# A change to a kernel

A Trainium2 kernel in Tile. Each change is traced through the code before it is run; then its result is given, and at the end why.

## The inputs

From the reference program:

~~~python
D_MODEL = 1024
BATCH = 1
SEQ = 512
DEPTH = 2
N_MIXERS = 2
N_META = 16
N_HEADS = 8
HEAD_DIM = D_MODEL // (2 * N_HEADS)
V_DIM = 2 * HEAD_DIM
CONV_WIDTH = 3
CONV_GROUPS = 8
D_FF = 4 * D_MODEL
Q_BLOCK = 128
RMS_EPS = 1e-6
N_ATTN_LAYERS = (DEPTH + 1) // 2
N_CONV_LAYERS = DEPTH // 2
DEPTH_2 = 1
CHUNK = 64
D_MIX = D_MODEL
D_POOL = D_MIX // 2
POOL_WINDOWS = (2, 4, 8, 16)
N_POOL_GROUPS = len(POOL_WINDOWS)
POOL_GROUP = D_POOL // N_POOL_GROUPS
D_RWKV = D_MIX - D_POOL
RWKV_HEAD = 64
N_RWKV_HEADS = D_RWKV // RWKV_HEAD
DECAY_LORA = 64
AAA_LORA = 64
D_SHIFT = 3 * D_RWKV + DECAY_LORA + AAA_LORA
D_IN = 2 * D_POOL + D_SHIFT + D_RWKV
NORM_EPS = 1e-6
GN_EPS = 64e-5
_drawn_inputs = setup_inputs
def setup_inputs(seed=0):
    out = dict(first_inputs(seed))
    for name, value in second_inputs(seed + 1).items():
        if name != "x":
            out[name + "_2"] = value
    return out
def setup_inputs(seed=0):
    import zlib
    import numpy as np
    out = dict(_drawn_inputs(seed))
    spreads = {}
    factors = {'pool_scale_2': 7.931,
     'a0_2': 6.386,
     'k_k_2': 21.71,
     'k_a_2': 3.415,
     'gn_gain_2': 6.109,
     'gn_bias_2': 28.195}
    for name, (base, spread) in spreads.items():
        noise = np.random.default_rng([zlib.crc32(name.encode()), seed]).standard_normal(out[name].shape)
        drawn = base * np.exp(spread * noise) if base else spread * noise
        out[name] = __import__('jax').numpy.asarray(drawn.astype(out[name].dtype))
    for name, factor in factors.items():
        out[name] = (out[name] * factor).astype(out[name].dtype)
    return out
~~~

## The kernel

This version passes the check below. Parts that the changes do not touch are left out, as marked.

~~~python
import math
from contextlib import ExitStack
import numpy as np
import concourse.bacc as bacc
import concourse.bass as bass
import concourse.tile as tile
from concourse import bass_utils, mybir
F32 = mybir.dt.float32
F32R = mybir.dt.float32r
I32 = mybir.dt.int32
AF = mybir.ActivationFunctionType
ALU = mybir.AluOpType
P = 128
D = 1024
KT = D // P
SEQ = 512
META = 16
L = SEQ + META
HEADS = 8
DFF = 4096
LO = 14
# ... lines 22 to 29 stand in the diff
    j = np.arange(L, dtype=np.float32)
    dist = p[:, None] - (j[None, :] - 400.0)
    bias = np.where(dist >= 0, -dist, NEG).astype(np.float32)
    q = np.arange(LO, META, dtype=np.float32)
    k = np.arange(META, dtype=np.float32)
    dm = q[:, None] - k[None, :]
    slopes = np.exp2(-8.0 * np.arange(1, HEADS + 1, dtype=np.float32) / HEADS)
    mb = np.where(dm >= 0, 0.0, NEG)[:, None, None, :] - slopes[None, :, None, None] * np.maximum(dm, 0.0)[:, None, None, :]
    mb = np.broadcast_to(mb, (2, HEADS, 2, META)).astype(np.float32)
    blk = np.kron(np.eye(2), np.ones((64, 64))).astype(np.float32)
    up = np.triu(np.ones((64, 64)), 0)
    strict = np.triu(np.ones((64, 64)), 1)
    mask = np.stack([np.tile(np.hstack(m), (2, 1)) for m in ((strict, up), (up, strict))], 1)
    reset = np.ones((P, 256))
    reset[:, ::64] = 0.0
    cnt = np.minimum(np.arange(1, 17)[None, :], np.array([2, 4, 8, 16])[:, None])
    return {
# ... lines 47 to 52 left out
        "c_meta": np.ascontiguousarray(mb).reshape(2, HEADS, 2, META),
    }
def slope(h):
    return float(2.0 ** (-8.0 * (h + 1) / HEADS))
class Net:
# ... lines 58 to 65 left out
    def show(self, name, ap):
        if self.dbg is not None and name in self.dbg:
            self.nc.sync.dma_start(out=self.dbg[name], in_=ap)
    def ps(self, shape, name, tag="mm"):
        return self.psum.tile(shape, F32, tag=tag, name=name, bufs=self.pbufs[tag])
    def spawn(self, gen, delay=0.0):
        task = [self.now + delay, gen]
        self.tasks.append(task)
        return task
    def tick(self, cost):
        self.now += cost
        for task in list(self.tasks):
            while task in self.tasks and task[0] <= self.now:
# ... lines 79 to 83 left out
    def join(self, *tasks):
        while any(t in self.tasks for t in tasks):
            self.tick(0.5)
    def weights(self, src, row, col, kt=KT, n=256, aside=0):
        nc = self.nc
        self.nw += 1
        v = lambda t: t.rearrange("p (k n) -> p k n", k=kt)
        raw = v(self.wp.tile([P, 2048], F32, tag="raw", name=f"raw{self.nw}", bufs=2))
        hi = v(self.wp.tile([P, 2048], F32R, tag="wh", name=f"wh{self.nw}"))
        lo = v(self.wp.tile([P, 2048], F32R, tag="wl", name=f"wl{self.nw}"))
        nc.sync.dma_start(out=raw, in_=src[row:row + P * kt, col:col + n].rearrange("(k p) c -> p k c", p=P))
        for j in range(4):
            s = slice(kt // 4 * j, kt // 4 * (j + 1))
            nc.scalar.copy(hi[:, s], raw[:, s])
            (nc.gpsimd if j < aside else nc.vector).tensor_tensor(lo[:, s], raw[:, s], hi[:, s].bitcast(F32), op=ALU.subtract)
        return hi, lo
    def gemm(self, out, w, wcol, x, cols, kx=None, kt=KT):
        wh, wl = w
        n = 0
        get = kx or (lambda t, k: t[:, k, cols[0]:cols[0] + cols[1]])
# ... lines 104 to 110 left out
    def rsqrt(self, v, shape, name):
        nc = self.nc
        y = self.tiny.tile(shape, F32, tag="ry", name=f"ry_{name}")
        t = self.tiny.tile(shape, F32, tag="rt", name=f"rt_{name}")
        c = 0.375
        nc.vector.tensor_scalar(y.bitcast(I32), v.bitcast(I32), -0.5, float(0x5F1FFFF9), op0=ALU.mult, op1=ALU.add)
        nc.vector.tensor_tensor(t, y, y, op=ALU.mult)
        nc.vector.scalar_tensor_tensor(t, t, -0.703952253 * c, v, op0=ALU.mult, op1=ALU.mult)
        nc.vector.scalar_tensor_tensor(y, t, 0.703952253 * 2.38924456 * c, y, op0=ALU.add, op1=ALU.mult)
        nc.vector.tensor_tensor(t, y, y, op=ALU.mult)
        nc.vector.scalar_tensor_tensor(t, t, 1.0 / c ** 2, v, op0=ALU.mult, op1=ALU.mult)
        nc.vector.scalar_tensor_tensor(t, t, -10.0 / 3.0, t, op0=ALU.add, op1=ALU.mult)
        nc.vector.scalar_tensor_tensor(y, t, 5.0, y, op0=ALU.add, op1=ALU.mult)
        return y
    def mean_eps(self, ps, shape, n, eps, name, tag="rv"):
        v = self.tiny.tile(shape, F32, tag=tag, name=f"rv_{name}")
        self.nc.vector.tensor_scalar(v, ps, 1.0 / n, eps, op0=ALU.mult, op1=ALU.add)
        return v
    def diag(self, f, ln, n, name):
        nc = self.nc
        out = []
        for i in range(n):
            dg = self.tiny.tile([P, P], F32, tag="dg", name=f"dg_{name}{i}")
            nc.vector.tensor_scalar(dg[:ln, :ln], self.ident[:ln, :ln], f[:ln, i:i + 1], None, op0=ALU.mult)
            out.append(dg)
# ... lines 136 to 139 left out
    def wait(self, st, i):
        while i not in st["ready"]:
            self.tick(0.5)
    def stat(self, acc, n, name):
        ln = {258: 86, 256: 128}[n]
        nt = n // ln
        ps = self.ps([P, 4], f"st_{name}", "at")
# ... lines 147 to 149 left out
    def setup(self):
        nc, a = self.nc, self.a
        c = self.const
        self.ident = c.tile([P, P], F32, name="ident")
        self.ones = c.tile([P, P], F32, name="ones")
        nc.scalar.dma_start(out=self.ident, in_=a["c_ident"])
# ... lines 156 to 158 left out
        at = 64
        nc.scalar.dma_start(out=rows[:at, :], in_=a["norm_g"].rearrange("l n (k p) -> (l n k) p", p=P))
        self.col["norm_g"] = 0
        self.vecA = c.tile([P, at], F32, name="vecA")
        ps = self.ps([P, P], "vps")
        nc.tensor.transpose(ps[:, :at], rows[:at, :], self.ident[:at, :at])
        nc.vector.tensor_copy(self.vecA[:, :at], ps[:, :at])
        self.hres = self.act.tile([P, KT, NC], F32, name="hres")
        self.xh = self.act.tile([P, KT, L], F32R, name="xh")
        self.xl = self.act.tile([P, KT, L], F32R, name="xl")
        self.m = self.act.tile([P, KT, NC], F32, name="m")
        self.rB = self.act.tile([P, L], F32, name="rB")
    def setup_rest(self):
# ... lines 172 to 174 left out
        at = 0
        for n in ("subln_g", "norm_gain_2", "pool_scale_2", "shift_mu_2", "w0_2", "a0_2", "k_k_2", "k_a_2", "r_k_2", "gn_gain_2", "gn_bias_2", "conv_w"):
            ap = a[n].rearrange("l h k -> l (h k)") if n == "r_k_2" else a[n]
            ap = ap.rearrange("l n (k p) -> (l n k) p" if n == "conv_w" else "l (k p) -> (l k) p", p=P)
            nc.sync.dma_start(out=rows[at:at + ap.shape[0], :], in_=ap)
            self.col[n] = at
            at += ap.shape[0]
        self.vecB = c.tile([P, P], F32, name="vecB")
        ps = self.ps([P, P], "vpsB")
        nc.tensor.transpose(ps[:, :at], rows[:at, :], self.ident[:at, :at])
        nc.vector.tensor_copy(self.vecB[:, :at], ps[:, :at])
        dv = lambda n, src, s1, s2: nc.vector.tensor_scalar(self.tile4(n), self.vB(src, 0, 4), s1, s2, op0=ALU.mult, op1=ALU.add)
# ... lines 187 to 194 left out
        self.sm = self.ca.tile([2, HEADS, 2, META], F32, name="sm", bufs=1)
        nc.sync.dma_start(out=self.sm, in_=a["c_meta"])
# ... lines 197 to 200 left out
        sm = c.tile([P, 2], F32, name="lamsm")
        nc.vector.tensor_reduce(sm, pr, axis=mybir.AxisListType.X, op=ALU.add)
        nc.scalar.activation(sm, sm, AF.Exp)
        self.lam = self.ca.tile([P, 1], F32, name="lamv")
        nc.vector.scalar_tensor_tensor(self.lam, sm[:, 0:1], LAM_INIT, sm[:, 1:2], op0=ALU.add, op1=ALU.subtract)
        self.sg = c.tile([P, 1], F32, name="sg")
        j = self.col["subln_g"]
        nc.vector.tensor_scalar(self.sg, self.vecB[:, j:j + 1], -math.sqrt(P) * (1.0 - LAM_INIT), None, op0=ALU.mult)
# ... lines 209 to 211 left out
    def vB(self, n, k0, k1=None):
        j = self.col[n] + k0
        return self.vecB[:, j:j + 1] if k1 is None else self.vecB[:, j:j + k1 - k0]
    def g(self, layer, n, k):
        j = self.col["norm_g"] + (layer * 4 + n) * KT + k
        return self.vecA[:, j:j + 1]
    def gk(self, layer, n, k0, k1):
        j = self.col["norm_g"] + (layer * 4 + n) * KT
        return self.vecA[:, j + k0:j + k1]
    def load(self, pool):
        nc, a = self.nc, self.a
        self.ss = self.tiny.tile([P, 5], F32, name="ss0", tag="ss0", bufs=1)
        nc.vector.memset(self.ss, 1.0)
        self.xt = {}
        self.vm = pool.tile([META, HEADS, P], F32, name="vm", bufs=1)
        self.xt[4] = self.vm.rearrange("p a b -> p (a b)")
        nc.sync.dma_start(out=self.xt[4][:META, :], in_=a["meta_tokens"])
# ... lines 229 to 234 left out
    def load_tile(self, pool, i):
        nc = self.nc
        n = META if i == 4 else P
        c0 = 0 if i == 4 else META + P * i
        xt = self.xt[i]
        for k0 in (0, 4):
            ps = self.ps([P, 4, P], f"xps{i}{k0}", "at")
            for k in range(4):
                nc.tensor.transpose(ps[:, k, :n], xt[:n, P * (k0 + k):P * (k0 + k + 1)], self.ident[:n, :n])
            xg = pool.tile([P, 4, P], F32, tag="aT", name=f"xg{i}{k0}", bufs=3)
            nc.vector.tensor_tensor(
                xg[:, :, :n], ps[:, :, :n], self.gk(0, 0, k0, k0 + 4).unsqueeze(2).to_broadcast([P, 4, n]), op=ALU.mult
            )
            hi = self.xh[:, k0:k0 + 4, c0:c0 + n]
            nc.scalar.copy(hi, xg[:, :, :n])
            nc.vector.tensor_tensor(self.xl[:, k0:k0 + 4, c0:c0 + n], xg[:, :, :n], hi.bitcast(F32), op=ALU.subtract)
            h0 = max(c0, LO)
            nc.scalar.copy(self.hres[:, k0:k0 + 4, h0 - LO:c0 + n - LO], ps[:, :, h0 - c0:n])
    def load_stat(self, pool, parts):
        nc = self.nc
        for i in parts:
            n = META if i == 4 else P
            xt = self.xt[i][:n, :]
            nc.scalar.activation(xt, xt, AF.Square, accum_out=self.ss[:n, i:i + 1])
        a, b = min(parts), max(parts) + 1
        v = self.mean_eps(self.ss[:, a:b], [P, b - a], D, EPS, f"x{a}")
        r = self.rsqrt(v, [P, b - a], f"x{a}")
        ps = self.ps([P, 512], f"rB{a}", "at")
        if a == 4:
            self.spread(ps, self.diag(r[:META], META, 1, f"x{a}"), META)
            nc.scalar.copy(self.rB[:, :META], ps[:, :META])
        else:
            n = P * (b - a)
            self.spread(ps, self.diag(r, P, b - a, f"x{a}"), P)
            nc.scalar.copy(self.rB[:, META + P * a:META + P * a + n], ps[:, :n])
    def attention(self, halves):
        with self.phase("attn") as pool:
            self.ca = pool
            self.setup()
            self.ready, self.vt, self.parked, self.done = set(), {}, [], 0
            self.spawn(self.head_steps(pool))
# ... lines 276 to 289 stand in the diff
        X = (self.xh, self.xl)
        w_in = self.a["w_in"][0]
        t = lambda n, h, bufs=2, dt=F32R: pool.tile([P, L], dt, tag=n, name=f"{n}_{h}", bufs=bufs)
        self.opnd = {}
        ws = {}
        def block(h, which, f, i):
            c0, n = ((0, 272), (272, 256))[i]
            if which == 1:
                c0, n = ((LO, 258), (272, 256))[i]
            ps = self.ps([P, 512], f"qkv{which}{h}{i}")
            self.gemm(ps[:, :n], ws[which], P * (h % 2), X, (c0, n))
            if h == 0 and which == 0:
                if i == 0:
                    self.load_stat(pool, (4,))
                self.load_stat(pool, (2 * i, 2 * i + 1))
            s = slice(c0, c0 + n)
            if which == 1:
# ... lines 307 to 309 left out
        def done(h, which, f):
            half = lambda c: (slice(64 * c, 64 * c + 64), slice(64 - 64 * c, 128 - 64 * c))
            if which == 0:
                ks, kl = [t(f"ks{c}", h) for c in range(2)], t("kl", h)
                for c in range(2):
                    s, o = half(c)
                    nc.scalar.copy(ks[c][s, :], f[s, :])
# ... lines 317 to 319 left out
            elif which == 1:
                qs = [t(f"qs{c}", h) for c in range(2)]
                for c in range(2):
                    s, o = half(c)
                    nc.scalar.copy(qs[c][s, LO:], f[s, LO:])
                    nc.vector.tensor_tensor(qs[c][o, LO:], f[s, LO:], qs[c][s, LO:].bitcast(F32), op=ALU.subtract)
                self.opnd[h][0] = qs
                self.ready.add(h)
            else:
                self.spawn(self.values(pool, h, f), 1.0)
        for which in range(3):
            ws[which] = self.weights(w_in, 0, (D, 0, 2 * D)[which])
# ... lines 332 to 342 left out
        for g in range(2, HEADS, 2):
            for which in range(3):
                ws[which] = self.weights(w_in, 0, (D, 0, 2 * D)[which] + 128 * g)
            order = ((0, 0), (0, 1), (0, 2), (1, 0), (1, 1), (1, 2)) if g not in VO else ((0, 0), (0, 1), (1, 0), (1, 1), (0, 2), (1, 2))
# ... lines 347 to 352 left out
    def values(self, pool, h, vf):
        nc = self.nc
        vt = pool.tile([P, 4, P], F32, tag="vt", name=f"vt{h}")
        ps = self.ps([P, 4, P], f"vtp{h}", "at")
        for i in range(4):
            nc.tensor.transpose(ps[:, i, :], vf[:, META + P * i:META + P * (i + 1)], self.ident)
        nc.scalar.copy(vt, ps)
        ps = self.ps([P, 4, P], f"vmp{h}", "at")
        nc.tensor.transpose(ps[:META, 0, :], vf[:, :META], self.ident)
        nc.vector.tensor_copy(self.vm[:, h, :], ps[:META, 0, :])
        self.vt[h] = vt
        return
        yield
    def scores(self, out, c, h, q0, nq, k0, nk):
        nc = self.nc
        qs, ks, kl = self.opnd[h]
        s = slice(64 * c, 64 * c + 64)
        nc.tensor.matmul(out, qs[c][:, q0:q0 + nq], ks[c][:, k0:k0 + nk], start=True, stop=False)
        nc.tensor.matmul(out, qs[c][s, q0:q0 + nq], kl[s, k0:k0 + nk], start=False, stop=True)
    def head_steps(self, pool):
        self.ab, self.amT, self.e, self.aT, self.o, self.l0 = {}, {}, {}, {}, {}, {}
        n = 0
        while n < 4 * HEADS + 2:
            h, i = divmod(n, 4)
            if h < HEADS and i == 0:
                while h not in self.ready:
                    yield -1.0
                self.head_begin(pool, h)
            if h < HEADS:
                yield from self.step_scores(pool, h, i)
            if n >= 1 and n - 1 < 4 * HEADS:
                self.step_transpose(pool, *divmod(n - 1, 4))
            yield -self.pace / 4
            if n >= 2:
                while (n - 2) // 4 not in self.vt:
# ... lines 388 to 391 left out
    def head_begin(self, pool, h):
# ... lines 393 to 395 left out
        for c in range(2):
            ps = self.ps([2, META], f"psm{h}{c}", "at")
            self.scores(ps, c, h, LO, 2, 0, META)
            nc.vector.tensor_tensor(self.sm[:, h, c, :], ps, self.sm[:, h, c, :], op=ALU.add)
        self.amT[h] = pool.tile([META, 4, P], F32, tag="amT", name=f"amT{h}", bufs=1)
    def step_scores(self, pool, h, i):
        nc = self.nc
        n = META + P * (i + 1)
        e = []
        mx = self.tiny.tile([P, 2], F32, tag="mx", name=f"mx{h}{i}")
# ... lines 406 to 408 left out
        for c in range(2):
            s = pool.tile([P, L], F32, tag=f"s{c}", name=f"s{h}{i}{c}")
            at = 0
            for w in ([n] if n <= 512 else [272, 256]):
                ps = self.ps([P, 512], f"sc{h}{i}{c}{at}", "at")
                self.scores(ps[:, :w], c, h, META + P * i, P, at, w)
                nc.vector.tensor_tensor_reduce(
                    out=s[:, at:at + w], in0=ps[:, :w], in1=self.ab[h][:, L - n + at:L - n + at + w], scale=-1.0,
                    scalar=(3.0e38 if at == 0 else mx[:, c:c + 1]), op0=ALU.add, op1=ALU.min, accum_out=mx[:, c:c + 1],
                )
                at += w
            nc.scalar.activation(
                s[:, :n], s[:, :n], AF.Exp, bias=mx[:, c:c + 1], scale=-1.0, accum_out=l[c]
            )
            e.append(s)
# ... lines 424 to 429 left out
    def step_transpose(self, pool, h, i):
        nc = self.nc
        e = self.e.pop((h, i))
        ps = self.ps([P, 4, P], f"aT{h}{i}", "at")
        pm = ps if i < 3 else self.ps([P, 4, P], f"am{h}{i}", "at")
        for j in range(i + 1):
            nc.tensor.transpose(ps[:, j, :], e[:, META + P * j:META + P * (j + 1)], self.ident)
        nc.tensor.transpose(pm[:META, 3, :], e[:, :META], self.ident)
        aT = pool.tile([P, 4, P], F32, tag="aT", name=f"aTs{h}{i}", bufs=3)
        nc.scalar.copy(aT[:, :i + 1, :], ps[:, :i + 1, :])
        nc.vector.tensor_copy(self.amT[h][:, i, :], pm[:META, 3, :])
        self.aT[h, i] = aT
    def step_value(self, pool, h, i):
# ... lines 443 to 445 left out
        o, aT, vt = self.o[h][:, i, :], self.aT.pop((h, i)), self.vt[h]
        nc.tensor.matmul(o, self.amT[h][:, i, :], self.vm[:, h, :], start=True, stop=False)
        for j in range(i + 1):
            nc.tensor.matmul(o, aT[:, j, :], vt[:, j, :], start=False, stop=(j == i))
        if i == 3:
            self.spawn(self.subln(pool, self.o.pop(h), h))
    def subln(self, pool, o, h):
        nc = self.nc
        ss = self.tiny.tile([P, 4], F32, tag="oss", name=f"oss{h}")
        sq = pool.tile([P, P], F32, tag="osq", name=f"osq{h}", bufs=1)
        for i in range(4):
            nc.scalar.activation(sq, o[:, i, :], AF.Square, accum_out=ss[:, i:i + 1])
        v = self.tiny.tile([P, 4], F32, tag="rv", name=f"rv_o{h}")
        l0 = self.l0.pop(h)
        nc.vector.scalar_tensor_tensor(v, l0, EPS * P, l0, op0=ALU.mult, op1=ALU.mult)
        nc.vector.tensor_tensor(v, v, ss, op=ALU.add)
        r = self.rsqrt(v, [P, 4], f"o{h}")
        on = pool.tile([P, 4, P], F32, tag="aT", name=f"on{h}", bufs=3)
        nc.vector.tensor_tensor(on, o, r.unsqueeze(2).to_broadcast([P, 4, P]), op=ALU.mult)
        yield 5.0
        ps = self.ps([P, 4, P], f"oT{h}", "at")
        for i in range(4):
            nc.tensor.transpose(ps[:, i, :], on[:, i, :], self.ident)
        src = ps.rearrange("p a b -> p (a b)")
        if self.parked is None:
            self.split(src, h, slice(2, NC), self.sg)
        else:
            nc.scalar.activation(self.m[:, h, 2:], src, AF.Identity, scale=self.sg)
            self.parked.append(h)
        self.done += 1
    def split(self, src, k, cols, scale):
        nc = self.nc
        hi = self.xh[:, k, cols]
        nc.scalar.activation(hi, src, AF.Identity, scale=scale)
        nc.vector.scalar_tensor_tensor(self.xl[:, k, cols], src, scale, hi.bitcast(F32), op0=ALU.mult, op1=ALU.subtract)
    def to_input(self, h, cols):
        nc = self.nc
# ... lines 483 to 496 stand in the diff
        nc.vector.tensor_reduce(l, s, axis=mybir.AxisListType.X, op=ALU.add)
# ... lines 498 to 533 stand in the diff
                ps = self.ps([P, 512], f"t{self.nw}_{c}{i}{j}")
                n = halves[i][1]
                self.gemm(ps[:, :n], w, P * j, x, halves[i])
                evac(ps[:, :n], 2 * c + j, i)
        for c in range(T0):
            w = self.weights(src, 0, 256 * c)
            for i in range(2):
                do(w, c, i)
        ws = {c: self.weights(src, 0, 256 * c, aside=W1) for c in range(T0, 4)}
        for i in range(2):
            for c in range(T0, 4):
                do(ws[c], c, i)
            self.end_half(st, i)
    def end_half(self, st, i):
        st["task"][i] = self.spawn(self.finish(st, i), 2.0)
    def begin(self, pool, halves, post, nxt, pre, fold=None):
        self.ns = getattr(self, "ns", 0) + 1
        st = {"id": f"s{self.ns}", "pool": pool, "halves": halves, "post": post, "next": nxt, "pre": pre, "fold": fold, "acc": {}, "out": {}, "task": {}, "ready": set()}
        return st
    def square_in(self, st, ap, d, i, key="acc", add=None):
        nc = self.nc
        n = st["halves"][i][1]
        if d == 0:
            st[key][i] = self.np.tile([P, 258], F32, tag=f"acc{i}", name=f"{key}{i}_{self.nw}", bufs=1)
            nc.scalar.activation(st[key][i][:, :n], ap, AF.Square)
        else:
            sq = self.np.tile([P, 258], F32, tag="sq", name=f"sq{key}{i}{d}_{self.nw}", bufs=2)
            nc.scalar.activation(sq[:, :n], ap, AF.Square)
            (add or nc.vector).tensor_tensor(st[key][i][:, :n], st[key][i][:, :n], sq[:, :n], op=ALU.add)
    def finish(self, st, i):
        nc = self.nc
        c0, n = st["halves"][i]
        cs = slice(c0, c0 + n)
        nm = f"{st['id']}_{i}"
        ps, ln, nt = self.stat(st["acc"][i], n, nm)
        sh = [ln, nt]
        if st["fold"]:
# ... lines 571 to 575 left out
            nc.vector.tensor_scalar(v, v, EPS, None, op0=ALU.add)
            r = self.rsqrt(v, sh, nm)
            nc.vector.tensor_tensor(r, r, c, op=ALU.mult)
        else:
            r = self.rsqrt(self.mean_eps(ps, sh, D, EPS, nm), sh, nm)
        dg = self.diag(r, ln, nt, nm)
        yield Y1[i]
        fb = self.ps([P, 512], f"fb_{nm}", "at")
        self.spread(fb, dg, ln)
        st["h2"] = st.get("h2", {})
        for d in range(KT):
# ... lines 587 to 589 left out
            (nc.gpsimd if d in HP[i] else nc.vector).tensor_tensor(h, h, t[:, :n], op=ALU.add)
            self.split(h, d, cs, st["next"](d))
# ... lines 592 to 594 left out
        if not SQ:
            for d in range(KT):
                self.square_in(st, self.hres[:, d, cs], d, i, "h2", nc.gpsimd)
        st["ready"].add(i)
        yield Y3
        ps, ln, nt = self.stat(st["h2"][i], n, "p" + nm)
        v = self.mean_eps(ps, [ln, nt], D, EPS, "p" + nm)
# ... lines 602 to 605 left out
        else:
            dg = self.diag(self.rsqrt(v, [ln, nt], "p" + nm), ln, nt, "p" + nm)
            yield Y4
            fb = self.ps([P, 512], f"pb_{nm}", "at")
            self.spread(fb, dg, ln)
            nc.scalar.copy(self.rB[:, cs], fb[:, :n])
    def put(self, ps, d, i, st):
        c0, n = st["halves"][i]
        self.nc.scalar.copy(self.m[:, d, c0:c0 + n], ps)
        self.square_in(st, ps, d, i)
    def attn_out(self, pool, halves, meta):
        nc = self.nc
        st = self.begin(pool, halves, lambda d: self.g(0, 1, d), lambda d: self.g(0, 2, d), "c")
        src = self.a["w_out"][0]
        def do(part, w, d, i):
            c0, n = halves[i]
            ps = self.ps([P, 512], f"ao{part}{d}{i}")
            kx = lambda t, k: t[:, 4 * part + k, c0:c0 + n]
            self.gemm(ps[:, :n], w, P * (d % 4), (self.xh, self.xl), None, kx, 4)
            m = self.m[:, d, c0:c0 + n]
            if part == 0:
                nc.scalar.copy(m, ps[:, :n])
            else:
                nc.vector.tensor_tensor(m, ps[:, :n], m, op=ALU.add)
                self.square_in(st, m, d, i)
# ... lines 631 to 648 stand in the diff
        fold = prev["out"]
        wu, wd = self.a["w_up"][layer], self.a["w_down"][layer]
        X = (self.xh, self.xl)
        st = self.begin(pool, halves, lambda d: self.g(layer, 3, d), nxt, pre, fold)
        at = {}
        def up(w, f, i):
            c0, n = halves[i]
            if f not in at:
                at[f] = tuple(pool.tile([P, NC], F32R, tag=t, name=f"{t}{layer}_{f}", bufs=10) for t in ("ah", "al"))
            ps = self.ps([P, 512], f"u{layer}_{f}{i}")
            self.gemm(ps[:, :n], w, P * (f % 2), X, halves[i])
            r = pool.tile([P, 258], F32, tag="ur", name=f"ur{layer}_{f}{i}", bufs=2)
            s = pool.tile([P, 258], F32, tag="us", name=f"us{layer}_{f}{i}", bufs=2)
            nc.scalar.activation(r[:, :n], ps[:, :n], AF.Relu)
            nc.vector.scalar_tensor_tensor(s[:, :n], ps[:, :n], 0.0, r[:, :n], op0=ALU.max, op1=ALU.mult)
            hi = at[f][0][:, c0:c0 + n]
            nc.scalar.copy(hi, s[:, :n])
            nc.vector.tensor_tensor(at[f][1][:, c0:c0 + n], s[:, :n], hi.bitcast(F32), op=ALU.subtract)
        def ups(f0, f1):
            for f in range(f0, f1, 2):
                w = self.weights(wu, 0, P * f)
# ... lines 670 to 672 left out
        def down(g, c, w, i):
            c0, n = halves[i]
            for j in range(2):
                d = 2 * c + j
                ps = self.ps([P, 512], f"d{layer}_{g}{d}{i}")
                kx = lambda t, k: at[8 * g + k][t][:, c0:c0 + n]
                self.gemm(ps[:, :n], w, P * j, (0, 1), None, kx)
                m = self.m[:, d, c0:c0 + n]
                if g == 0:
                    nc.scalar.copy(m, ps[:, :n])
                else:
                    nc.vector.tensor_tensor(m, ps[:, :n], m, op=ALU.add)
                    if g == 3:
                        self.square_in(st, m, d, i)
        ws = [self.weights(wu, 0, 256 * c, aside=W2) for c in range(H0)]
        for i in range(2):
            self.wait(prev, i)
            for f in range(2 * H0):
                up(ws[f // 2], f, i)
        ups(2 * H0, 10)
        for g in range(3):
            for c in range(4):
                w = self.weights(wd, D * g, 256 * c)
# ... lines 696 to 698 left out
        for c in range(T0):
            w = self.weights(wd, D * 3, 256 * c)
            for i in range(2):
                down(3, c, w, i)
        ws = {c: self.weights(wd, D * 3, 256 * c, aside=W1) for c in range(T0, 4)}
        for i in range(2):
            for c in range(T0, 4):
                down(3, c, ws[c], i)
            self.end_half(st, i)
        return st
    def conv(self, pool, hin, hout, prev):
        nc = self.nc
        w_in = self.a["w_in"][1]
        X = (self.xh, self.xl)
        byh = pool.tile([P, KT, SEQ], F32R, name="byh", bufs=1)
        byl = pool.tile([P, KT, SEQ], F32R, name="byl", bufs=1)
        r2 = pool.tile([P, NC], F32, name="r2", bufs=1)
        rB = self.rB
        cw = lambda j, d: self.vB("conv_w", KT * j + d)
        uc = {}
        def half(ws, p, i):
# ... lines 720 to 724 left out
            def out(which, d):
                ps = self.ps([P, 512], f"c{which}{d}{i}", "o" if p == 0 and which == 0 else "mm")
                self.gemm(ps[:, :n], ws[which], P * (d % 2), X, hin[i])
# ... lines 728 to 731 left out
            def gated(d):
                if i == 0:
                    uc[d] = pool.tile([P, NC], F32, tag="uc", name=f"uc{d}", bufs=4)
                nc.vector.tensor_tensor(uc[d][:, c0:c0 + n], pu[d][:, :n], cs[d][:, :n], op=ALU.mult)
            ds = (2 * p, 2 * p + 1)
            if p == 0:
# ... lines 738 to 741 left out
                self.join(prev["task"][i])
# ... lines 743 to 753 left out
            for j in range(2):
                d = 2 * p + j
                ps = self.ps([P, 512], f"cb{d}{i}")
                self.gemm(ps[:, :on], ws[2], P * j, X, hout[i])
                y = pool.tile([P, 256], F32, tag="cy", name=f"cy{d}{i}", bufs=2)
                nc.scalar.activation(y, uc[d][:, o0:o0 + on], AF.Identity, scale=cw(2, d))
                for s in (1, 2):
                    nc.vector.scalar_tensor_tensor(y, uc[d][:, o0 - s:o0 - s + on], cw(2 - s, d), y, op0=ALU.mult, op1=ALU.add)
# ... lines 762 to 765 left out
                nc.scalar.copy(hi, b)
                nc.vector.tensor_tensor(byl[:, d, o0 - 2:o0 - 2 + on], b, hi.bitcast(F32), op=ALU.subtract)
        for p in range(4):
            ws = [self.weights(w_in, 0, D * j + 256 * p, aside=W2 if p == 0 else 0) for j in (1, 2, 0)]
            for i in range(2):
                half(ws, p, i)
        st = self.begin(pool, hout, lambda d: self.g(1, 1, d), lambda d: self.g(1, 2, d), "c")
        self.tail(self.a["w_out"][1], (byh, byl), [(c - 2, n) for c, n in hout], lambda ps, d, i: self.put(ps, d, i, st), st)
        return st
    def phase(self, name, bufs=2, **kw):
        return self.tc.tile_pool(name=name, bufs=bufs, reuse_waits="tile", **kw)
    def block1(self):
        ha, hb = [(0, 258), (258, 256)], [(2, 256), (258, 256)]
        self.pbufs = {"mm": 3, "at": 3, "o": 2}
        self.pace = PACE
# ... lines 781 to 794 left out
    def head(self, st):
        ws = [self.weights(self.a["w_in_2"][0], 0, 1024 + 512 * j, aside=W2) for j in range(3)]
        for i in range(2):
            self.wait(st, i)
            c0, n = st["halves"][i]
# ... lines 800 to 803 left out
            for t in range(6):
                ps.append(self.ps([P, 512], f"zh{i}{t}", "o" if t < 2 else "mm"))
                self.gemm(ps[t][:, :n], ws[t // 2], P * (t % 2), (self.xh, self.xl), (c0, n))
                if t == HD:
                    self.join(st["task"][i])
# ... lines 809 to 812 left out
class Mixer:
    HALVES = [(2, 256), (258, 256)]
    E = [slice(0, 64), slice(64, 128)]
# ... lines 816 to 818 left out
    def slot(self, tag, shape, name, size=None):
        n = int(np.prod(shape[1:]))
        t = (self.brief if tag == "BK" else self.pool).tile([P, size or n], F32, tag=tag, name=name, bufs=1)[:, :n]
        if len(shape) == 2:
            return t
        names = "abcd"[: len(shape) - 1]
        return t.rearrange(f"p ({' '.join(names)}) -> p {' '.join(names)}", **dict(zip(names, shape[1:])))
    def two(self, tag, shape, name):
        if tag in self.BIG:
            assert len(shape) == 2
            return self.g4[:, self.BIG.index(tag), :shape[1]]
        return self.slot(tag, shape, name, 528)
    def one(self, tag, shape, name):
        return self.slot(tag, shape, name, 260)
    def consts(self, pool):
        nc, a = self.nc, self.a
        t = lambda n, shape: pool.tile(shape, F32, name=n, bufs=1)
        self.blk, self.mask, self.reset = t("blk", [P, P]), t("mask", [P, 2, P]), t("reset", [P, 256])
        self.inv, self.lora = t("inv", [P, 4, 16]), t("lora", [P, 512])
        for dst, src in (
            (self.blk, a["c_blk"]), (self.mask.rearrange("p a b -> p (a b)"), a["c_mask"]), (self.reset, a["c_reset"]),
            (self.inv.rearrange("p a b -> p (a b)"), a["c_inv"]), (self.lora[:64], a["w_up_2"][0]), (self.lora[64:], a["a_up_2"][0]),
        ):
            nc.scalar.dma_start(out=dst, in_=src)
        self.center = t("center", [P, P])
        nc.vector.scalar_tensor_tensor(self.center, self.blk, -1.0 / 64, self.net.ident, op0=ALU.mult, op1=ALU.add)
        self.mu1 = t("mu1", [P, 13])
        nc.vector.tensor_scalar(self.mu1, self.net.vB("shift_mu_2", 0, 13), -1.0, 1.0, op0=ALU.mult, op1=ALU.add)
        self.sel = self.blk[:, 0:P:64]
    def weights(self, src, row, col, n):
        nc, net = self.nc, self.net
        net.nw += 1
        v = lambda t: t[:, :4 * n].rearrange("p (k n) -> p k n", k=4)
        raw = v(self.wp.tile([P, 512], F32, tag="raw", name=f"raw{net.nw}", bufs=2))
        hi = v(self.wp.tile([P, 512], F32R, tag="wh", name=f"wh{net.nw}", bufs=3))
        lo = v(self.wp.tile([P, 512], F32R, tag="wl", name=f"wl{net.nw}", bufs=3))
        nc.sync.dma_start(out=raw, in_=src[row:row + 512, col:col + n].rearrange("(k p) c -> p k c", p=P))
        nc.scalar.copy(hi, raw)
        (nc.gpsimd if net.nw % 8 < self.share else nc.vector).tensor_tensor(lo, raw, hi.bitcast(F32), op=ALU.subtract)
        return hi, lo
    def project(self, col, out, mid=None):
        nc, net = self.nc, self.net
        ps = [net.ps([P, 512], f"z{col}_{i}") for i in range(2)]
        for j in range(2):
            wh, wl = self.weights(self.a["w_in_2"][0], 512 * j, col, P)
# ... lines 864 to 880 left out
    def shift(self, i, z):
# ... lines 882 to 884 left out
        nc.scalar.activation(d, z[:, :SEQ], AF.Identity, scale=self.net.vB("shift_mu_2", i))
        nc.vector.scalar_tensor_tensor(z[:, 1:], z[:, 1:], self.mu1[:, i:i + 1], d, op0=ALU.mult, op1=ALU.add)
        return z[:, 1:]
    def operands(self):
        t = lambda n, shape: self.pool.tile(shape, F32, name=n, bufs=1)
# ... lines 890 to 907 left out
    def values(self, q, v):
        nc, net = self.nc, self.net
        ps = net.ps([P, 4, P], f"vT{q}", "pr")
        for t in range(4):
            nc.tensor.matmul(ps[:, t, :], v[:, P * t:P * (t + 1)], self.center, start=True, stop=True)
        for par in range(2):
            src = ps[64 * par:64 * par + 64]
            nc.scalar.copy(self.V[64:, par::2, q, :], src[:, :, :64])
            nc.scalar.copy(self.V[:64, par::2, q, :], src[:, :, 64:])
    def keys(self, q, k):
        nc, net = self.nc, self.net
        ps = net.ps([P, 4, 2], f"ks{q}", "pr")
        for hf in range(2):
            sq = self.one("tmp", [P, 256], f"ksq{q}{hf}")
# ... lines 922 to 927 left out
    def decay(self, q, hf, r, k, v, wa, rk):
# ... lines 929 to 943 left out
        nc.scalar.activation(tg, tg, AF.Identity, bias=1.0)
# ... lines 945 to 948 left out
        nc.scalar.activation(Ei, G, AF.Exp, scale=cc)
        nc.gpsimd.tensor_copy(self.pc[:, q, cs], E[:, :, 64])
        ws = []
# ... lines 952 to 956 left out
        nc.scalar.activation(k2, ta, AF.Identity, scale=d4("ka1"), bias=d4("ka2"))
# ... lines 958 to 970 left out
        ps = net.ps([P, 512], f"bo{nm}", "pr")
# ... lines 972 to 1019 left out
        ps = net.ps([P, 4, P], f"BT{nm}", "ys")
# ... lines 1021 to 1076 left out
    def recur(self):
# ... lines 1078 to 1083 left out
        for c in range(8):
# ... lines 1085 to 1093 left out
            nc.scalar.copy(x, xs)
            if c < 7:
                nxt = self.state(c + 1)
                pre = self.one(("E", "Ei")[odd], [P, 4, 64], f"pre{c}")
                for h, e in zip(E, range(2)):
                    nc.gpsimd.tensor_tensor(
                        pre[h], SV[h, :, e, :], self.pc[h, :, c:c + 1].to_broadcast([64, 4, 64]), op=ALU.mult)
# ... lines 1101 to 1110 left out
            nc.scalar.copy(SV[E[0], :, 0, :], sa[E[0]])
            nc.scalar.copy(SV[E[1], :, 1, :], sa[E[1]])
            if c < 7:
# ... lines 1114 to 1116 left out
                for e in range(2):
                    nc.vector.tensor_tensor(nxt[E[e], :, e, :], sb[E[e]], pre[E[e]], op=ALU.add)
# ... lines 1119 to 1125 left out
            if odd:
                net.spawn(self.groupnorm(c // 2, Y))
            net.now += 3.5
            yield self.rpace
    def groupnorm(self, p, Y):
# ... lines 1131 to 1133 left out
        sq = self.two("gz", [P, 8, 64], f"gsq{nm}")
        nc.scalar.activation(sq, Yf, AF.Square)
        vs = net.tiny.tile([P, 8], F32, tag="gvs", name=f"vs{nm}")
        nc.vector.tensor_reduce(vs, sq, axis=mybir.AxisListType.X, op=ALU.add)
        r = net.rsqrt(net.mean_eps(vs, [P, 8], 64, 64e-5, nm), [P, 8], nm)
        nc.vector.tensor_tensor(Yf, Yf, r.unsqueeze(2).to_broadcast([P, 8, 64]), op=ALU.mult)
        yield 6.0
        while not (self.inputs_done and self.ngated == 4):
            yield 1.0
        ps = net.ps([P, 4, 2, 64], f"yT{nm}", "pr")
        for q in range(4):
            for c in range(2):
                for e, h in enumerate(self.E):
                    o = self.E[1 - e]
                    nc.tensor.matmul(ps[h, q, c, :], Y[o, q, c, :], net.ident[o, o], start=True, stop=True)
        net.now += 1.4
        y = self.two("gz", [P, 4, P], f"yf{nm}")
        sl = slice(P * p, P * p + P)
        nc.vector.tensor_tensor(y, ps.rearrange("p q c t -> p q (c t)"), self.g4[:, :, sl], op=ALU.mult)
        nc.vector.tensor_tensor(y, y, self.bv[:, :, sl], op=ALU.add)
        self.put(y, slice(4, 8), sl, 0.5)
        self.pairs_done += 1
    def gate(self, col, s, mid=None):
# ... lines 1157 to 1159 left out
        nc.scalar.activation(t, s, AF.Tanh, scale=0.5)
        nc.vector.scalar_tensor_tensor(s, t, 1.0, s, op0=ALU.add, op1=ALU.mult)
        return s
    def gated(self, gates):
        nc, net = self.nc, self.net
        for q in range(4):
            while self.prepped < q or len(gates) <= q:
                yield 1.0
            s = gates[q]
            nc.vector.scalar_tensor_tensor(self.bv[:, q], self.bv[:, q], net.vB("gn_bias_2", q), s, op0=ALU.add, op1=ALU.mult)
            nc.gpsimd.tensor_scalar(s, s, net.vB("gn_gain_2", q), 1.0, op0=ALU.mult, op1=ALU.mult)
        self.ngated = 4
    def put(self, y, k, sl, scale=1.0):
        nc, net = self.nc, self.net
        hi = net.xh[:, k, sl]
        nc.scalar.activation(hi, y, AF.Identity, scale=scale)
        nc.vector.scalar_tensor_tensor(net.xl[:, k, sl], y, scale, hi.bitcast(F32), op0=ALU.mult, op1=ALU.subtract)
    def pooled(self, i, mid):
# ... lines 1178 to 1184 left out
        for j in range(i + 1):
# ... lines 1186 to 1188 left out
            nc.gpsimd.tensor_tensor(n[:, sh:], s[:, sh:], s[:, :16 + SEQ - sh], op=ALU.add)
# ... lines 1190 to 1196 left out
        sg = self.gate(512 + P * i, self.ya[i])
        def last():
# ... lines 1199 to 1201 left out
            nc.vector.scalar_tensor_tensor(self.ya[i], ps, net.d4["psh"][:, i:i + 1], sg, op0=ALU.mult, op1=ALU.mult)
        return last
    def product(self):
        nc, net = self.nc, self.net
        for cb in range(8):
            wh, wl = self.weights(self.a["w_out_2"][0], 0, P * cb, P)
            for i, (c0, n) in enumerate(self.HALVES):
# ... lines 1209 to 1218 left out
                nc.scalar.copy(t, ps[:, :n])
                nc.gpsimd.tensor_tensor(x, x, t, op=ALU.add)
    def resident(self):
        nc, net = self.nc, self.net
        own = [self.late.tile([P, 4, 512], F32R, name=f"w{n}", bufs=1) for n in "hl"]
        self.wo = [own, [x[:, :4, :512] for x in (net.xh, net.xl)]]
        for j in range(2):
            hi, lo = self.wo[j]
            for c in range(4):
                cs = slice(P * c, P * c + P)
                raw = self.wp.tile([P, 512], F32, tag="raw", name=f"rw{j}{c}", bufs=2).rearrange("p (k n) -> p k n", k=4)
                src = self.a["w_out_2"][0][512:, 512 * j + P * c:512 * j + P * c + P]
                nc.sync.dma_start(out=raw, in_=src.rearrange("(k p) c -> p k c", p=P))
                nc.scalar.copy(hi[:, :, cs], raw)
                nc.gpsimd.tensor_tensor(lo[:, :, cs], raw, hi[:, :, cs].bitcast(F32), op=ALU.subtract)
    def rows(self, t):
        nc, net = self.nc, self.net
        ts = slice(P * t, P * t + P)
        ps = [net.ps([P, 512], f"x{t}{j}", "pr" if t % 2 and j else "mm") for j in range(2)]
        for j in range(2):
            for k in range(4):
                nc.tensor.matmul(
                    ps[j][:, P * k:P * k + P], net.hres[:, 4 * j + k, 2 + P * t:2 + P * t + P], net.ident,
                    start=(k == 0), stop=False, skip_group_check=True)
                net.tick(0.2)
        while self.pairs_done <= t:
            net.tick(0.5)
        ss = net.tiny.tile([P, 2], F32, tag="fss", name=f"fss{t}")
        for j in range(2):
# ... lines 1248 to 1255 left out
            nc.scalar.activation(
                self.two("gz", [P, 512], f"fsq{t}{j}"), ps[j], AF.Square, scale=1.0 / 32, accum_out=ss[:, j:j + 1])
        v = net.tiny.tile([P, 1], F32, tag="fv", name=f"fv{t}")
        nc.vector.scalar_tensor_tensor(v, ss[:, 0:1], EPS, ss[:, 1:2], op0=ALU.add, op1=ALU.add)
        r = net.rsqrt(v, [P, 1], f"f{t}")
        for j in range(2):
            c = slice(512 * j, 512 * j + 512)
            o = self.late.tile([P, 512], F32, tag="fo", name=f"fo{t}{j}", bufs=3)
            nc.vector.scalar_tensor_tensor(o, ps[j], r, self.gain[:, c], op0=ALU.mult, op1=ALU.mult)
            nc.sync.dma_start(out=self.a["out"][0, ts, c], in_=o)
    def others(self, gates):
# ... lines 1267 to 1270 left out
        for q in range(4):
            gates.append(self.gate(2688 + P * q, self.g4[:, q, :SEQ], (pl, None, None, self.take_ya)[q]))
            yield
    def take_ya(self):
        nc, net = self.nc, self.net
        for i in range(4):
            hi = net.xh[:, i, :SEQ]
            nc.scalar.copy(hi, self.ya[i])
            (nc.gpsimd if i in PQ else nc.vector).tensor_tensor(
                net.xl[:, i, :SEQ], self.ya[i], hi.bitcast(F32), op=ALU.subtract)
    def heads(self):
        for q in range(2):
            tiles = [self.shift(4 * j + q, self.row(3 * q + j)) for j in range(3)]
            self.net.spawn(self.intake(q, *tiles))
# ... lines 1285 to 1292 left out
    def stream(self, wa):
        first = second = None
        for n in range(10):
# ... lines 1296 to 1304 left out
            if n < 8:
                yield 2.0
                while q not in self.rkv:
# ... lines 1308 to 1314 left out
    def run(self, st):
        nc, net = self.nc, self.net
        net.pbufs = {"mm": 3, "pr": 2, "xa": 1, "sb": 1, "ys": 1}
        with net.phase("wp2", 2) as self.wp, net.phase("psum2", 1, space=bass.MemoryType.PSUM) as net.psum, ExitStack() as mix:
# ... lines 1319 to 1324 left out
            self.inverted, self.early = False, 0
            self.ngated, self.rpace, self.ppace = 0, RP, PP
            self.share = SH1
            net.spawn(self.heads(), DH)
            wa = self.shifted(12, self.row(6))
            nc.scalar.activation(wa[:64], wa[:64], AF.Tanh)
            task = net.spawn(self.stream(wa))
            gates = []
            net.spawn(self.gated(gates))
            rest = self.others(gates)
            for q in (2, 3):
                while self.prepped < q - 2:
                    next(rest)
                tiles = [self.shifted(4 * j + q, self.row(3 * (q % 2) + j)) for j in range(3)]
                net.spawn(self.intake(q, *tiles))
            self.share = SH2
            for _ in rest:
                pass
            self.inputs_done = True
            self.aside = AS
            self.product()
            while not self.inverted:
                net.tick(0.5)
            brief.close()
            self.late = mix.enter_context(net.phase("late"))
            self.gain = self.late.tile([P, D], F32, name="gain", bufs=1)
            nc.scalar.dma_start(out=self.gain, in_=self.a["final_gain_2"].partition_broadcast(P))
            self.resident()
            for t in range(4):
                self.rows(t)
            while task in net.tasks or net.tasks:
                net.tick(0.5)
DBG = {}
# ... lines 1358 to 1365 stand in the diff
IT = 4.0
RM = 0.8
PQ = (0, 1, 2, 3)
YI, AS = 3.0, 1
RP, PP = 0.5, 1.0
INPUTS = [
    "x", "meta_tokens", "norm_g", "w_in", "w_out", "lambda_params", "subln_g", "conv_w", "w_up", "w_down",
    "norm_gain_2", "w_in_2", "pool_w_2", "pool_scale_2", "shift_mu_2", "w0_2", "w_up_2", "a0_2", "a_up_2", "k_k_2",
    "k_a_2", "r_k_2", "gn_gain_2", "gn_bias_2", "w_out_2", "final_gain_2",
]
def emit(nc, tc, ctx, aps, dbg=None):
    net = Net(nc, tc, ctx, aps, dbg)
    with tc.manual_schedule(engines={nc.tensor.engine}):
        st = net.block1()
        Mixer(net).run(st)
def kernel(**inputs):
# ... lines 1382 to 1384 left out
    aps = {n: nc.dram_tensor(n, v.shape, mybir.dt.from_np(v.dtype), kind="ExternalInput").ap() for n, v in arrays.items()}
# ... lines 1386 to 1391 left out
~~~

## The check

Each version is built for the chip and then run in the instruction-level simulator with its race detector on. The run must end, and the outputs must be finite and agree with the reference within bounds. A version can fail by a data race, a semaphore race, a deadlock, NaN or inf, wrong values, a read of memory that it has not written, or a refusal by the build. The simulator fills memory that was never written with NaN and refuses most reads of bytes that still belong to an earlier tile. Tile gives a tile its slot at its first write; tiles of one tag take their slots in the order in which the code first writes them, while other ready work may be reordered; a deadlock over slots is found when the kernel is built.

## Change 1, to the kernel above

~~~diff
--- before.py
+++ after.py
@@ -22,8 +22,8 @@
 NC = L - LO
 EPS = 1e-6
 LAM_INIT = 0.2
-PACE = 3.9
-PACE2 = 2.0
+PACE = 3.7
+PACE2 = 2.2
 NEG = -1.0e30
 def constants():
     p = np.arange(P, dtype=np.float32)
@@ -276,14 +276,15 @@
             self.load(pool)
             for i in (4, 0, 1):
                 self.load_tile(pool, i)
+            early, late = (self.spawn(self.meta_queries(pool, b)) for b in range(2))
             self.qkv(pool)
             self.pace = PACE2
-            meta = self.spawn(self.meta_queries(pool))
-            for cols in (slice(halves[1][0], NC), slice(2, halves[1][0])):
+            self.join(early)
+            for i in range(2):
                 for h in self.parked:
-                    self.to_input(h, cols)
+                    self.to_input(h, slice(halves[1][0] if i else 2 * (h > 3), NC if i else halves[1][0]))
             self.parked = None
-            out = self.attn_out(pool, halves, meta)
+            out = self.attn_out(pool, halves, late)
         return out
     def qkv(self, pool):
         nc = self.nc
@@ -483,14 +484,15 @@
         hi, m = self.xh[:, h, cols], self.m[:, h, cols]
         nc.scalar.copy(hi, m)
         nc.vector.tensor_tensor(self.xl[:, h, cols], m, hi.bitcast(F32), op=ALU.subtract)
-    def meta_queries(self, pool):
-        nc = self.nc
-        s = self.sm
-        t = lambda shape, name: pool.tile(shape, F32, name=name, bufs=1)
-        mx, l = t([2, HEADS, 2], "m_mx"), t([2, HEADS, 2], "m_l")
-        wide = lambda v: v.unsqueeze(3).to_broadcast([2, HEADS, 2, META])
-        while HEADS - 1 not in self.amT or len(self.vt) < HEADS:
+    def meta_queries(self, pool, b):
+        nc = self.nc
+        hs = slice(4 * b, 4 * b + 4)
+        while not all(h in self.amT and h in self.vt for h in range(4 * b, 4 * b + 4)):
             yield 1.0
+        s = self.sm[:, hs]
+        t = lambda shape, n: pool.tile(shape, F32, tag=n, name=f"{n}{b}", bufs=1)
+        mx, l = t([2, 4, 2], "m_mx"), t([2, 4, 2], "m_l")
+        wide = lambda v: v.unsqueeze(3).to_broadcast([2, 4, 2, META])
         nc.vector.tensor_reduce(mx, s, axis=mybir.AxisListType.X, op=ALU.max)
         nc.vector.tensor_tensor(s, s, wide(mx), op=ALU.subtract)
         nc.scalar.activation(s, s, AF.Exp)
@@ -498,36 +500,33 @@
         nc.vector.reciprocal(l, l)
         nc.vector.tensor_scalar(l[:, :, 1:2], l[:, :, 1:2], self.lam[:2, :], None, op0=ALU.mult)
         nc.vector.tensor_tensor(s, s, wide(l), op=ALU.mult)
-        am = t([2, HEADS, META], "m_a")
+        am = t([2, 4, META], "m_a")
         nc.vector.tensor_tensor(am, s[:, :, 1, :], s[:, :, 0, :], op=ALU.subtract)
         yield 5.0
-        ps = self.ps([META, HEADS, 2], "m_aT", "at")
-        for h in range(HEADS):
-            nc.tensor.transpose(ps[:, h, :], am[:, h, :], self.ident[:2, :2])
-        aT = t([META, HEADS, 2], "m_aTs")
+        ps = self.ps([META, 4, 2], f"m_aT{b}", "at")
+        for j in range(4):
+            nc.tensor.transpose(ps[:, j, :], am[:, j, :], self.ident[:2, :2])
+        aT = t([META, 4, 2], "m_aTs")
         nc.vector.tensor_copy(aT, ps)
         yield 2.0
-        ps = self.ps([P, HEADS, 2], "m_oT", "at")
-        os, ss = [], t([2, 8], "m_ss")
-        for b in range(2):
-            ob = self.ps([2, 4, P], f"m_o{b}", "at")
-            o = pool.tile([2, 4, P], F32, tag="aT", name=f"m_os{b}", bufs=3)
-            sq = pool.tile([2, 4, P], F32, tag="aT", name=f"m_sq{b}", bufs=3)
-            for j in range(4):
-                nc.tensor.matmul(ob[:, j, :], aT[:, 4 * b + j, :], self.vm[:, 4 * b + j, :], start=True, stop=True)
-            nc.scalar.activation(sq, ob, AF.Square)
-            nc.vector.tensor_reduce(ss[:, 4 * b:4 * b + 4], sq, axis=mybir.AxisListType.X, op=ALU.add)
-            nc.scalar.copy(o, ob)
-            os.append(o)
-        v = self.mean_eps(ss, [2, 8], 1.0, EPS * P, "m")
-        r = self.rsqrt(v, [2, 8], "m")
-        for b in range(2):
-            nc.vector.tensor_tensor(os[b], os[b], r[:, 4 * b:4 * b + 4].unsqueeze(2).to_broadcast([2, 4, P]), op=ALU.mult)
+        ob = self.ps([2, 4, P], f"m_o{b}", "at")
+        for j in range(4):
+            nc.tensor.matmul(ob[:, j, :], aT[:, j, :], self.vm[:, 4 * b + j, :], start=True, stop=True)
+        o = pool.tile([2, 4, P], F32, tag="aT", name=f"m_os{b}", bufs=3)
+        sq = pool.tile([2, 4, P], F32, tag="aT", name=f"m_sq{b}", bufs=3)
+        ss = t([2, 4], "m_ss")
+        nc.scalar.activation(sq, ob, AF.Square)
+        nc.vector.tensor_reduce(ss, sq, axis=mybir.AxisListType.X, op=ALU.add)
+        r = self.rsqrt(self.mean_eps(ss, [2, 4], 1.0, EPS * P, f"m{b}"), [2, 4], f"m{b}")
+        nc.vector.tensor_tensor(o, ob, r.unsqueeze(2).to_broadcast([2, 4, P]), op=ALU.mult)
         yield 5.0
-        for b in range(2):
-            for j in range(4):
-                nc.tensor.transpose(ps[:, 4 * b + j, :], os[b][:, j, :], self.ident[:2, :2])
-        self.split(ps, slice(0, HEADS), slice(0, 2), self.sg)
+        ps = self.ps([P, 4, 2], f"m_oT{b}", "at")
+        for j in range(4):
+            nc.tensor.transpose(ps[:, j, :], o[:, j, :], self.ident[:2, :2])
+        if self.parked is None:
+            self.split(ps, hs, slice(0, 2), self.sg)
+        else:
+            nc.scalar.activation(self.m[:, hs, :2], ps, AF.Identity, scale=self.sg)
     def tail(self, src, x, halves, evac, st):
         def do(w, c, i):
             for j in range(2):
@@ -631,18 +630,21 @@
         ws = [self.weights(src, 0, 512 * c, 4, 512) for c in range(2)]
         while self.done < 4:
             self.tick(0.5)
-        for i in (1, 0):
-            if i == 0:
-                self.join(meta)
-            for d in range(KT):
-                do(0, ws[d // 4], d, i)
+        for d in range(KT):
+            do(0, ws[d // 4], d, 0)
+        for d in range(BF):
+            do(0, ws[d // 4], d, 1)
         while self.done < HEADS:
             self.tick(0.5)
-        ws = [self.weights(src, 512, 512 * c, 4, 512) for c in range(2)]
-        for i in range(2):
-            for d in range(KT):
-                do(1, ws[d // 4], d, i)
-            self.end_half(st, i)
+        self.join(meta)
+        ws = [ws, [self.weights(src, 512, 512 * c, 4, 512) for c in range(2)]]
+        for d in range(KT):
+            do(1, ws[1][d // 4], d, 0)
+        self.end_half(st, 0)
+        for part, d0 in ((0, BF), (1, 0)):
+            for d in range(d0, KT):
+                do(part, ws[part][d // 4], d, 1)
+        self.end_half(st, 1)
         return st
     def mlp(self, pool, layer, halves, prev, nxt, pre):
         nc = self.nc
@@ -1358,8 +1360,9 @@
 T0, H0 = 1, 3
 Y1, Y2, Y3, Y4, SQ = (2.0, 3.0), 0.4, 5.0, 3.0, 1
 HD = 3
+BF = 4
 Y5, DH = 4.0, 2.0
-VO = ()
+VO = (4, 6)
 W1, W2, HP = 0, 2, ((), ())
 SH1, SH2, SH3 = 0, 5, 0
 ABP = 1
~~~

### Trace

**Step 1. Inventory.**
- PACE, PACE2: emission timing of `head_steps` only.
- `attention`: two `meta_queries` tasks are spawned before `qkv`. `join(early)` follows, and `to_input` gets per-head column ranges of `xh`, `xl`, `m`.
- `meta_queries`: handles four heads per call. Touches `sm[:, hs]`, tags m_mx, m_l, m_a, m_aTs, m_ss (bufs=1), "aT" (bufs=3) and PSUM "at". It ends in `xh/xl` or in `m[:, hs, :2]`.
- `attn_out`: new order of parts and halves, with four weight pairs named at once.
- BF = 4, VO = (4, 6): the V blocks of heads 4..7 move behind K and Q of their pair.

**Step 2. Names at the first poll.** `amT` is created inside `head_steps`, and `meta_queries` reads it at its first resume. `head_steps` is spawned first, before the `load` calls, and `for task in list(self.tasks)` serves tasks in spawn order. Its body assigns `amT` before its first yield, so the name exists. `self.sm`, `lam` and `sg` are read after the `while`. `head_begin` has already used `self.sm` for the same heads, and `setup_rest` sets all three.

**Step 3. `sm` rows.** For b=0, `s = self.sm[:, 0:4]` is [2,4,2,16]. `head_begin(h)` adds both c before it assigns `amT[h]`, so the condition covers all four heads. Head 4 later writes `sm[:, 4]`, a disjoint row. `wide(mx)` is [2,4,2,16], `am` is [2,4,16], and `aT[:, j, :]` is [16,2] against `vm[:, 4b+j, :]` [16,128]; all agree. The `vm` rows exist, because `values` writes them before `vt[h]`.

**Step 4. Operands.** `tensor_tensor(o, ob, r...)` has one PSUM input and one SBUF input on VectorE, with fp32 output to SBUF. The Trainium skill's PSUM page allows one PSUM tensor input. `activation(self.m[:, hs, :2], ps, ...)` is [P,4,2] on both sides. The four transposes and the four matmuls with `start=True` in one bank write disjoint columns, and none accumulates afterwards, so cleared has_written bits do no harm.

**Step 5. Do columns 0:2 reach `xh` for every head?** Heads 4..7: `to_input` uses `2*(h>3)` = 2, so it leaves 0:2 alone. `late` must then take the `split` branch, that is, finish after `parked = None`. It needs `vt[7]`; V of head 7 is the last block of `qkv` and is spawned with delay 1.0, then yields of 5+2+5 follow. `join(early)` would have to last about 12 units to break this. `early` became eligible once `amT[3]` and `vt[3]` were both set, about four heads of projection before, so the join returns at once.
Heads 0..3: `early` writes `m[:, 0:4, :2]` if it ends with `parked` a list, which the join guarantees. `to_input` copies slice(0,258) only for h in `parked`. If head 3 were not parked yet, its two columns would be lost. Can that be? Head 3's last value step is n=17 of 34. K, Q and V of four more heads are emitted (48 gemm blocks in all, 24 after head 3). The stepping must keep near the projection, because `ks`, `qs` have two buffers: K of head 7 needs the last scores of head 5, n=23. With n=23 already emitted near that point, n=17 is behind it, and `subln` needs only 5 more units. Head 3 is parked. The exact tick costs are left out.

**Step 6. `m` reuse.** `attn_out` overwrites `m` only after the copies in code order, and Tile tracks the WAR. After `parked = None` neither `subln` nor `late` writes `m`. No stale value is left.

**Step 7. The "aT" slots with `early` inside the head stream.** Long holders are `on` (5 units) and meta `o` (5 units). The third slot carries aT_k. Transposes(k) come first, then value(k-1), then value(k). With one slot left, the copy of aT_k waits for value(k-1), which stands earlier on PE than value(k), so progress holds. `sq` is written before `o`. At worst it waits for value(k-1), which does not need it, and it is freed after the reduce. The old code held two meta `o` tiles together; the new one holds one. A second `on` comes a full head later. No cycle is found.

**Step 8. bufs=1 tags shared by early and late.** Early's last use of m_aTs is its matmuls, and m_a's is its transposes; all are emitted long before `vt[7]`. Late's first writes wait on completed work. PSUM "at": `ob` is consumed before the yield, and the `m_oT` tile is now allocated only for its transposes, shorter than before.

**Step 9. Weights in `attn_out`.** Four pairs: p0c0, p0c1, p1c0, p1c1. `wp`'s default bufs is left out, but `qkv` keeps three live. Part 0, half 1, d=0..3 uses p0c0 (`d // 4` = 0) and comes before the new loads, so p0c0 is released. Then p0c1, p1c0 and p1c1 are live: three. p1c1 waits for PE work already issued. Three buffers are enough because BF = 4.

**Step 10. Order of sums.** Half 0: part 0 d=0..7, then part 1 d=0..7. Half 1: part 0 d=0..3, later 4..7, then part 1 0..7. Every `m` slice is copied before it is added to, and `square_in` sees d=0 first. `end_half(st, 0)` lets `finish` rewrite `xh` columns 0:258 while half 1 reads 258:514, which is disjoint. Part 0 of half 0 reads 0:2 of heads 0..3, ready by step 5. Part 1 reads heads 4..7 after `join(meta)` and `done == 8`.

**Step 11. VO.** For g=4 the order is K4,Q4,K5,Q5,V4,V5. `head_steps` waits at n=18 for `vt[4]`. Does K5 need anything beyond that? Its `ks` slot comes from head 3, whose last scores are n=15, before the stall. K7 before V6 needs head 5's n=23, and the stall on `vt[6]` is at n=26. So no Python-level or slot cycle is forced. K5 is emitted a third of a head earlier, so a late n=15 would make the `ks` copy wait on scores behind it in PE order. That blocks only if the lag fills the projection tiles. PACE falls to 3.7, which moves the scores earlier. Lines 347-352 are left out.

**Step 12. Weighing.** No certain fault is found. Possible ones, in order met: a slot deadlock from the VO order (step 11), then lost meta columns if head 3 were unparked (step 5). The riskiest new access is the `to_input` read of `m[:, h, 0:2]`, closed by `self.join(early)` with `2 * (h > 3)`. The forecast is a pass.

Verdict before the run: it passes the check (chance of passing: 77 in 100).

### Result

The version passed the check.

## Why change 1 passed

A near version deadlocked:

~~~text
DeadlockException: Deadlock detected!
Tile wh16_3508 (needed by I-3511, InstTensorCopy from kernel.py::97) is waiting for a slot of tag 'wh' of pool 'wp' (bufs=3); all of that tag's slots are held by wh13_3045, wh14_3057, wh15_3496.
Tile raw18_4014 (needed by I-4017, InstDMACopy from kernel.py::94) is waiting for a slot of tag 'raw' of pool 'wp' (bufs=2); all of that tag's slots are held by raw16_3507, raw17_4002.
If the tiles on a line above must be live at the same time, raise bufs= for their tag or give some of them another tag.
  line 1390, in kernel: with tile.TileContext(nc) as tc:
~~~

From that version to this one:

~~~diff
--- before.py
+++ after.py
@@ -23,6 +23,6 @@
 EPS = 1e-6
 LAM_INIT = 0.2
-PACE = 3.9
-PACE2 = 2.0
+PACE = 3.7
+PACE2 = 2.2
 NEG = -1.0e30
 def constants():
@@ -1361,7 +1361,7 @@
 Y1, Y2, Y3, Y4, SQ = (2.0, 3.0), 0.4, 5.0, 3.0, 1
 HD = 3
-BF = 0
+BF = 4
 Y5, DH = 4.0, 2.0
-VO = ()
+VO = (4, 6)
 W1, W2, HP = 0, 2, ((), ())
 SH1, SH2, SH3 = 0, 5, 0
~~~

The easiest place to break is the weight ring in `attn_out`. Part 1 of half 0 now comes before the end of part 0 of half 1, so both pairs in `ws = [ws, [...]]` overlap, while the message gives `wh` only three slots.

`qkv` uses twelve weight numbers (four groups of three), so 13 and 14 are the part 0 pair and 15 and 16 the part 1 pair. With `BF = 0`, no block of `do(0, ws[d // 4], d, 1)` is emitted before `do(1, ws[1][d // 4], d, 0)`. The TensorE order is the code's, by `manual_schedule`. At d=4 part 1 needs `wh16_3508`. Its slot waits on `wh13_3045`, whose last readers, part 0 blocks d=0..3 of half 1, stand behind that block. That is the cycle. `raw16_3507` is held because its copy into `wh16_3508` cannot run, so `raw18_4014` is a consequence.

With `BF = 4`, `for d in range(BF)` emits exactly the d=0..3 blocks (`d // 4` = 0) before part 1. Pair 13 is then dead when 16 needs a slot, and the live pairs are 14, 15 and 16. The deciding rule, slots held until the last reader in a fixed TensorE order, comes from the code and the message. `VO` and the paces also differ, but the held names point at `BF`.

On a chip. No chip run of this version is shown, and a pass in the simulator leaves that open.

The trace in hindsight. The forecast was right. Step 9 decided it: it listed the pairs, put p0c0's last reader before the new loads, counted three live and said "Three buffers are enough because BF = 4". One remark in step 8 is false: the `m_oT` tile is not held for a shorter time than before. Tile gives a slot at the first write, and in the old code the first write to that tile was also its transposes, after the last yield, so moving the `self.ps` call changes nothing there. The verdict did not rest on it. The buffer count in step 9 rested on a left-out default, inferred from `qkv` keeping three pairs live; the message confirms bufs=3. Step 5 leaned on left-out tick costs and step 11 on the unprinted loop tail. The pass settles that head 3's two meta columns arrive and that the `VO` order causes no deadlock here. Step 12 named the `to_input` read as riskiest and the `VO` order as the possible deadlock, although the thinnest margin was the one in step 9.

To carry over. When a reordering makes two weight sets overlap under a fixed TensorE order, list each pair's last reader and check that a pair is dead before the first block that needs one pair more than the tag's bufs.
